# A change to a kernel

A Trainium2 kernel in raw Bass. Each change is traced through the code before it is run; then its result is given, and at the end why.

## The inputs

From the reference program:

~~~python
D_MODEL = 1024
BATCH = 1
SEQ = 256
DEPTH = 2
GRID_W = 64
CTX_LEN = 256
N_MOD = 6
EPS = 1e-6
D_CONV = D_MODEL // 2
CONV_WIDTH = 31
D_POOL = D_MODEL // 2
POOL_WINDOWS = (2, 4, 8, 16)
POOL_GROUP = D_POOL // len(POOL_WINDOWS)
EVEN_IN = 2 * D_CONV + D_POOL
EVEN_MIX = D_CONV + D_POOL
MLA_HEADS = 4
Q_LORA = D_MODEL // 4
KV_LORA = D_MODEL // 8
QK_NOPE = 128
QK_ROPE = 64
V_HEAD = 128
DIFF_HEADS = 4
DIFF_QK = 64
DIFF_V = 128
DIFF_QK_COLS = DIFF_HEADS * 2 * DIFF_QK
Q_COLS = Q_LORA + DIFF_QK_COLS
KV_COLS = KV_LORA + QK_ROPE + DIFF_QK_COLS + DIFF_HEADS * DIFF_V
ODD_IN = Q_COLS + KV_COLS
ODD_MIX = MLA_HEADS * V_HEAD + DIFF_HEADS * DIFF_V
MLA_SCALE = (QK_NOPE + QK_ROPE) ** -0.5
DIFF_SCALE = DIFF_QK ** -0.5
ROPE_BASE = 10000.0
Q_BLOCK = 128
N_EXPERTS = 32
N_GROUPS = 8
EXPERTS_PER_GROUP = N_EXPERTS // N_GROUPS
TOP_K = 2
D_EXPERT = 256
N_EVEN = (DEPTH + 1) // 2
N_ODD = DEPTH // 2
kernel_name = "hybrid_conv_pool_mla_diffattn_moe_dit"
~~~

The reference program's inputs, by name, type and shape:

~~~text
x: float32 [1, 256, 1024]
c: float32 [1, 1024]
ctx: float32 [1, 256, 1024]
c_ctx: float32 [1024]
mod_w: float32 [2, 1024, 6144]
mod_b: float32 [2, 6144]
norm_g: float32 [2, 2, 1024]
even_w_in: float32 [1, 1024, 1536]
conv_dw_w: float32 [1, 31, 512]
conv_dw_b: float32 [1, 512]
conv_ln_g: float32 [1, 512]
conv_ln_b: float32 [1, 512]
pool_w: float32 [1, 4, 128, 128]
pool_scale: float32 [1, 512]
even_w_out: float32 [1, 1024, 1024]
odd_w_in: float32 [1, 1024, 1984]
mla_g_cq: float32 [1, 256]
mla_w_uq: float32 [1, 256, 768]
mla_g_ckv: float32 [1, 128]
mla_w_ukv: float32 [1, 128, 1024]
qk_g_mla: float32 [1, 2, 192]
qk_g_diff: float32 [1, 2, 64]
diff_lambda: float32 [1, 4, 64]
diff_sub_g: float32 [1, 128]
odd_w_out: float32 [1, 1024, 1024]
router_w: float32 [1024, 32]
router_b: float32 [32]
moe_w_gate: float32 [2, 32, 1024, 256]
moe_w_up: float32 [2, 32, 1024, 256]
moe_w_down: float32 [2, 32, 256, 1024]
~~~

## The kernel

This version passes the check below. Parts that the changes do not touch are left out, as marked.

~~~python
from contextlib import ExitStack
import math
import numpy as np
import concourse.bass as bass
from concourse import mybir
P = 128
D = 1024
KC = D // P
NT = 4
HALF = 256
TOK = 512
N_MOD = 6
# ... lines 13 to 17 left out
GROUPS = 8
# ... lines 19 to 26 left out
STEPS = 2 * GROUPS
# ... lines 28 to 36 left out
def moe_plan(layer):
# ... lines 38 to 40 left out
    return tokens // P, c, over, GROUPS * c + over
CONST = {}
_at = 0
for _name, _w in (("ident", 128), ("lower", 128), ("ones", 1), ("iota64", 128), ("iota128", 128), ("sel", 4), ("sel32", 32), ("tok", 4), ("iota", 32),
# ... lines 45 to 49 left out
def constants():
# ... lines 51 to 60 left out
    put("sel", (r[:, None] // 64 == np.arange(4)[None, :] // 2) & (r[:, None] % 32 == np.arange(4)[None, :] % 2))
# ... lines 62 to 89 left out
    for u in range(STEPS):
        out += [("gu", L, 2 * u), ("gu", L, 2 * u + 1)]
        if u:
            out.append(("down", L, u - 1))
    return out + [("down", L, STEPS - 1)]
def stream_plan():
    def pair(L, v):
        return [("mod", L, v, h) for h in (0, 1)]
    out = pair(0, 0) + pair(0, 1)
# ... lines 99 to 107 stand in the diff
    for v in (2, 3, 4, 5):
        out += pair(1, v)
    out += [("wout", 1, h) for h in (0, 1)]
    return out + expert_units(1)
def slot_plan(stream):
# ... lines 113 to 119 stand in the diff
        if u in early:
            return 0, early.index(u)
        if u in LATER:
            return 2, LATER.index(u)
        return 1, held[at]
    for n, u in enumerate(stream):
        expert = u[0] in ("gu", "down")
        if n > where_second and (not expert or WORK_SLOT not in free):
            free.sort(key=order)
        if expert and WORK_SLOT not in free:
            late = [at for at in free if stream[held[at]][0] == "wout" or stream[held[at]][:3] == ("mod", 1, 5)]
# ... lines 131 to 135 left out
        if not expert and WORK_SLOT in free:
            free = [at for at in free if at not in LENT]
        if n > RING and all(stream[held[at]] in early or stream[held[at]][0] == "wout" for at in free if at in held) and len(free) == RING:
            free.sort(key=lambda at: early.index(stream[held[at]]) if stream[held[at]] in early else len(early) + held[at])
        at = free.pop(0)
        free.append(at)
        last = held.get(at)
        if last is not None and at >= RING and stream[last][1] != u[1]:
            last = None
# ... lines 145 to 151 stand in the diff
def generator_kernel(nc, a, out):
    STREAM = stream_plan()
    where = {u: n for n, u in enumerate(STREAM)}
    PLACES = slot_plan(STREAM)
    with ExitStack() as ctx:
        def sb(name, shape, dt=F32):
            return ctx.enter_context(nc.sbuf_tensor(name, shape, dt))
        sems = {}
        def sem(name):
            if name not in sems:
                sems[name] = ctx.enter_context(nc.semaphore(name))
            return sems[name]
# ... lines 164 to 168 left out
        mods = sb("mods", [P, 2, N_MOD, KC, 2])
# ... lines 170 to 177 left out
        MR = sb("MR", [P, 2, 512])
        rows = MR[:, 0, 0:384].rearrange("p (b d) -> p b d", b=3)
# ... lines 180 to 182 left out
        bank = [ctx.enter_context(nc.psum_tensor(f"bank{i}", [P, 512], F32)) for i in range(8)]
        xa = nc.dram_tensor("x_rows", (TOK, D), F32, kind="Internal").ap()
        HALVES = "t (h c) -> (t h) c"
        def C(name, lo=0, hi=None):
            s, e = CONST[name]
            return cst[:, s + lo:(e if hi is None else s + hi)]
        ident = C("ident")
# ... lines 190 to 227 left out
        def load_sources(u):
            n = where[u]
            if u[0] == "mod":
# ... lines 231 to 233 left out
            if u[0] == "wout":
                return whole(n, a["wout_pack"][2 * u[1] + u[2]])
            if u[0] == "oin":
# ... lines 237 to 247 left out
            base = used[0]
            r = {}
            for name, w in (("score", nt * 32), ("biased", nt * 32), ("hl", nt * 16 * 2), ("m12", nt * 8 * 3), ("gs", nt * 8),
                            ("gm", nt), ("G", nt * 8 + 8), ("sel4", nt * 8), ("w4", nt * 8), ("wsum", nt), ("winv", nt),
                            ("sc1", nt * 8), ("rank", nt), ("q", nt), ("m", nt), ("tile", nt), ("isov", nt), ("tmp", nt * 2), ("ov", 8),
                            ("excl", 8), ("posf", nt), ("gov", 8)):
                r[name] = cut(w)
            used[0] = base
            return r
        ITEMS = ([("ckv", t, 0) for t in range(4)] + [("ql", t, 0) for t in (2, 3)]
# ... lines 258 to 264 stand in the diff
        UNITS = [(0, 2 * a + b, t) for a in range(2) for t in range(2) for b in range(2)] + [(1, h, t) for h in range(4) for t in range(2)]
        def score_bank(i, m):
            return 2 * (i % 2) + (m if UNITS[i][0] else i // 2 % 2)
        wk = WORK
        big = wk[:, 0:1024]
        onehot = wk[:, 1024:1536]
        brhs = wk[:, 1536:1536 + 4 * 132]
        cwt = wk[:, 2048:2048 + 44]
        msk = wk[:, 2092:2092 + 22]
        HE = [wk[:, 1024 + 256 * i:1280 + 256 * i] for i in (0, 1)]
# ... lines 275 to 279 left out
        ROW_GATES = [GB[:, 1, 0:512], GB[:, 1, 512:1024], MR[:, 0, :], MR[:, 1, :]]
# ... lines 281 to 300 left out
        LNS = hT[:, 0:4, :]
        stats = cut(24)
        mv = cut(8)
        lrs = cut(4)
        class Chain:
            def __init__(self, eng, name):
                self.eng, self.s, self.n = eng, sem(name), 0
            def __call__(self, ins):
                self.n += 1
# ... lines 310 to 315 stand in the diff
                [B[:, 3072 + 512 * h:3584 + 512 * h] for h in (0, 1)], [wk[:, 512 * h:512 * h + 512] for h in (0, 1)]]
        SUM_STEPS = {6: 2, 7: 1, 8: 3, 9: 1, 11: 9, 13: 9, 14: 5}
        def freed(n):
            u = STREAM[n]
            if u[0] == "mod" and u[1:3] in SUMMED:
                return "sum_done", 4 * TAPS + 2 * KC * SUMMED.index(u[1:3]) + KC * (u[3] + 1)
            if u[0] == "mod":
                return "mod_mm", MOD_PAIRS.index(u[1:3]) + 1
            if u[0] == "win":
                return ("glu_mm", 4 * u[1] + 4) if u[1] < 2 else ("pool_mm", 4)
            if u[0] == "wout":
                return "out_mm", 8 * u[1] + (u[2] + 1) * (4, 2)[u[1]]
            if u[0] == "oin":
# ... lines 329 to 367 left out
        OUTT = [[hw[:, 3072:3584], MR[:, 0, :]], [wk[:, 1024:1536], wk[:, 1536:2048]]]
# ... lines 369 to 371 left out
        NORMED = ("kd", "ckv", "ql", "qd", "qm", "kvm")
        BLOCKS = {"kd": 4, "qd": 4, "ckv": 1, "ql": 2, "qm": 3, "kvm": 3}
        def project_pe(pe, loaded, sum_columns):
            def source(i):
# ... lines 376 to 381 left out
                if kind in OIN:
                    lo, hi = OIN[kind]
                    n = where[("oin", kind)]
                    if t == (2 if kind in ("ql", "qd") else 0):
# ... lines 386 to 389 left out
                else:
                    n = where[("lora",)]
                    lora = pieces(n)[0]
                    if kind == "kvm" and t == 0 and p == 0:
                        loaded(pe, n)
                        pe.wait_ge(sem("cols"), sum(it[0] in ("ckv", "ql") for it in ITEMS))
# ... lines 396 to 428 left out
        def attention_pe(pe, sum_rows):
# ... lines 430 to 478 left out
            pe.wait_ge(sem("mod_cols"), 9)
# ... lines 480 to 490 left out
        def attention_scalar(act, gate_rows):
            def cols(i):
# ... lines 493 to 502 left out
                elif kind == "qd":
                    ins = act.activation(qdT[:, :, tq], four, ACT.Copy)
                elif kind == "ckv":
                    ins = act.activation(ckvT[:, tk], src[:, 0:P], ACT.Identity, scale=par[:, R_GCKV:R_GCKV + 1])
                elif kind == "ql":
# ... lines 508 to 516 left out
            for i, (kind, t, p) in enumerate(ITEMS):
# ... lines 518 to 532 left out
                else:
                    w = {"kd": 512, "qd": 512, "ckv": 192, "ql": 256, "qm": 384}[kind]
# ... lines 535 to 582 left out
            gate_rows("a1", (1,), (2, 3))
        def moe_scalar(act, L, gate_rows, hcols, experts):
            nt, c, over, ntile = moe_plan(L)
            score = routing(L)["score"]
            if L == 0:
                act.wait_ge(sem("logit_parts"), 2)
                act.activation(MR[:, 0, 0:HALF], bank[0][:, 0:HALF], ACT.Copy).then_inc(sem("logit_rows"), 1)
            act.wait_ge(sem("logit_parts"), (3, 5)[L])
            act.activation(MR[:, 0, nt * P - HALF:nt * P], bank[1][:, 0:HALF], ACT.Copy).then_inc(sem("logit_rows"), 1)
# ... lines 592 to 610 left out
            for h in range(2):
# ... lines 612 to 615 left out
                else:
                    for k in range(4):
                        ins = act.activation(HG[1][0][:, 4 * h + k, :], bank[7 - 7 * h][:, ST * k:ST * k + ST], ACT.Identity,
                                             bias=mods[:, 1, 3, 4 * h + k, 1:2], scale=gsc[:, 1, 1, 4 * h + k, 1:2])
# ... lines 620 to 626 left out
        def second_tile(eng, L, g):
            return eng.value_load(smalli[0:1, 40 + g:41 + g], min_val=0, max_val=1)
# ... lines 629 to 631 left out
        def turned_by(L, g):
            return (GROUPS - 1) * L + g
# ... lines 634 to 657 left out
        def overflow_pe(pe, L):
            n = overflow_count(pe, L)
            with pe.If(n > 0):
                pe.wait_ge(sem("y_used_0"), GROUPS * (L + 1))
# ... lines 662 to 698 left out
        def overflow_vector(dve, L):
            c = moe_plan(L)[1]
            n = overflow_count(dve, L)
            with dve.If(n > 0):
# ... lines 703 to 705 left out
                with dve.Fori(0, n) as j:
# ... lines 707 to 724 left out
                    else:
                        dve.tensor_tensor(by_half(HG[1][0]), turned_halves(), by_half(gsc[:, 1, 1, :, 1:2].to_broadcast([P, KC, ST])), ALU.mult).then_inc(sem("over_t11"), 1)
                        dve.wait_ge(sem("over_t11"), 4 * j + 1)
                        dve.tensor_tensor(HG[1][0], HG[1][0], mods[:, 1, 3, :, 1:2].to_broadcast([P, KC, ST]), ALU.add).then_inc(sem("over_hg1"), 1)
# ... lines 729 to 757 left out
        def overflow_pool(pool, L, n):
            c = moe_plan(L)[1]
            with pool.If(n > 0):
                with pool.Fori(0, n) as j:
# ... lines 762 to 765 left out
                    grp = pool.value_load(smalli[0:1, bass.ds(j + 26, 1)], min_val=0, max_val=GROUPS - 1)
# ... lines 767 to 785 left out
        def nth(tag):
            return ("a0", "m0", "a1", "m1").index(tag)
        def gates_before(tag):
            return {"a0": 0, "r0": 4, "m0": 8, "a1": 10, "m1": 12}[tag]
        def ht_before(tag, i):
            return {"a0": (0, 0), "m0": (16, 16), "a1": (28, 20), "m1": (36, 28)}[tag][i]
        RAW_BANKS = ((4, 6), (5, 7))
        LAST_BANKS = (4, 6, 7, 1)
        shifted = MR[:, 1, 256:256 + EXPERTS]
        shift_rows = MR[0:2, 1, 288:288 + EXPERTS]
        rws = MR[:, 1, 0:KC * EXPERTS].rearrange("p (k e) -> p k e", k=KC)
# ... lines 797 to 804 left out
        def _(sp):
            def load(n, pairs):
                at, before, last = PLACES[n]
                if last is not None:
                    s, v = freed(last)
                    if s in ("gu_done", "down_done"):
                        expert_slot_freed(sp, STREAM[last][1], s, v)
# ... lines 812 to 846 left out
            def save_rows(L):
                sp.wait_ge(sem("x_added"), (8, 20)[L])
                for j, t in enumerate(x_tiles(f"m{L}")):
                    sp.dma_start(xa[j * P:(j + 1) * P, :], X[:, t, :]).then_inc(sem("x_saved"), 16)
            sp.dma_start(rows[96:128, 0, :], a["norm_g"].rearrange("i n (c p) -> (i n c) p", p=P)).then_inc(sem("rows_in"), 16)
            sp.dma_start(rows[0:96, 0, :], a["mod_b"].rearrange("i (v p) -> (i v) p", p=P)).then_inc(sem("rows_in"), 16)
            sp.dma_start(rows[0:124, 1, :], a["conv_dw_w"][0].rearrange("t (c p) -> (t c) p", p=P)).then_inc(sem("rows_in"), 16)
            for n, u in enumerate(STREAM):
                if n == 1:
# ... lines 856 to 862 stand in the diff
                    for t in range(NT):
                        sp.dma_start(X[:, t, :], xa[t * P:(t + 1) * P, :]).then_inc(sem(("x_in", "x_back")[t // 2]), 16)
                load(n, load_sources(u) if u[0] not in ("gu", "down") else expert_sources(u[1], u[2], n, u[0]))
            sp.wait_ge(sem("x_saved"), 96)
        @block.tensor
        def _(pe):
            pe.wait_ge(sem("rows_in"), 16 * 14)
            pe.wait_ge(sem("const_in"), 16)
            pe.transpose(bank[7][:, 0:128], rows[:, 0, :], ident)
# ... lines 872 to 877 left out
            def mod_multiply(i):
                if i:
                    pe.wait_ge(sem("mod_rows"), i)
                for h in (0, 1):
                    loaded(pe, where[("mod",) + MOD_PAIRS[i] + (h,)])
                    mm = mod_part(i, MOD_BANK[i], range(4 * h, 4 * h + 4))
                    if i == 0 and h == 0:
                        busy(5, 12)
                mm.then_inc(sem("mod_mm"), 1)
            def mod_part(i, b, ks):
                for k in ks:
                    for h in (0, 1):
                        at = 64 * h + 32 * (k % 2)
                        w = columns(where[("mod",) + MOD_PAIRS[i] + (k // 4,)], 1024 * (k % 4) + 512 * h, 512)
# ... lines 892 to 902 stand in the diff
                mod_turn(i)
            def sum_columns(j):
                pe.wait_ge(sem("mod_cols"), 8)
                pe.wait_ge(sem("sum_done"), 4 * TAPS + 2 * KC * (j + 1))
                for k in range(KC):
                    mm = pe.matmul(bank[7][:, 16 * j + 2 * k:16 * j + 2 * k + 2], SUMS[j][k // 4][:, P * (k % 4):P * (k % 4) + P],
                                   C("ones").to_broadcast([P, 2]), start=True, stop=True)
                mm.then_inc(sem("mod_turned"), 1)
            def sum_rows():
                pe.wait_ge(sem("sum_done"), 4 * TAPS + 2 * KC)
                pe.wait_ge(sem("exp_done"), len(UNITS))
                for h in range(2):
                    pe.matmul(bank[2 + h][:, :], C("ones").to_broadcast([P, P]), SUMS[0][h], start=True, stop=True).then_inc(sem("gate_mms"), 1)
            def sum_moe_rows():
                pe.wait_ge(sem("sum_done"), 4 * TAPS + 8 * KC)
                pe.wait_ge(sem("gate_rows"), gates_before("a1") + 1)
                for h in range(2):
                    mm = pe.matmul(bank[2][ST * h:ST * h + ST, :], C("ones").to_broadcast([P, ST]), SUMS[3][h], start=True, stop=True)
                mm.then_inc(sem("gate_mms"), 1)
            def turn_pair(tag, i, ks):
                pe.wait_ge(sem("xs"), 4 * nth(tag) + 2 * i + 2)
                for k in ks:
                    u = KC * i + k
                    if u >= 4:
                        pe.wait_ge(sem(f"ht_{k % 2}"), ht_before(tag, k % 2) + u // 2 - 1)
                    for j in range(2):
                        mm = pe.transpose(bank[u % 4][:, j * P:(j + 1) * P], XS[tag[0]][:, 2 * i + j, k * P:(k + 1) * P], ident)
                    mm.then_inc(sem("turned"), 1)
            def spread_last():
                def products(tiles):
                    for n, (t, h) in enumerate(SPREAD):
                        half = slice(ST * h, ST * h + ST)
# ... lines 935 to 943 stand in the diff
                    products(1)
                pe.nop()
            def turn_raw(L, j):
                pe.wait_ge(sem("x_added"), (7, 19)[L] + j)
                for h in range(2):
                    if j == 1 and h == 1:
                        pe.wait_ge(sem("logit_rows"), (1, 4)[L])
                    for k in range(4):
                        mm = pe.transpose(bank[RAW_BANKS[j][h]][:, k * P:(k + 1) * P], X[:, 2 + j, 512 * h + k * P:512 * h + (k + 1) * P], ident)
                    mm.then_inc(sem("raw_turned"), 1)
            def shift_row(L):
                for k in range(KC):
                    mm = pe.matmul(bank[7][0:2, 0:EXPERTS], mods[:, L, 3, k, :], rw[:, k, :], start=k == 0, stop=k == KC - 1)
# ... lines 957 to 966 left out
            def gates(tag, L, v, streams, banks):
                n = 0
                for s in streams:
                    for h in range(2):
                        for c in range(4):
                            mm = pe.matmul(bank[banks[n]][:, c * P:(c + 1) * P],
                                           mods[:, L, v, 4 * h + c, s:s + 1].to_broadcast([P, P]), ident, start=True, stop=True)
                        mm.then_inc(sem("gate_mms"), 1)
                        n += 1
            def moe_gates(banks):
                for n, col in enumerate((mods[:, 0, 5, :, 0:1], gdiff.unsqueeze(2))):
# ... lines 978 to 983 left out
            def row_gates(banks):
                cols = (gsc[:, 0, 1, :, 0:1], gsc_diff.unsqueeze(2), mods[:, 0, 3, :, 0:1], shift_diff.unsqueeze(2))
# ... lines 986 to 992 left out
            def project_out(L, lhs, tiles):
                for h in range(2):
                    n = where[("wout", L, h)]
# ... lines 996 to 1006 left out
            def route(L):
# ... lines 1008 to 1012 left out
                def turn_logits(n, b, tiles):
                    pe.wait_ge(sem("logit_rows"), n)
                    for j, t in enumerate(tiles):
                        mm = pe.matmul(bank[b][:, j * 32:j * 32 + 32], MR[:, 0, t * P:(t + 1) * P], C("sel32"), start=True, stop=True)
# ... lines 1017 to 1047 left out
                    h_rows(range(2, 4))
                pe.wait_ge(sem("groups"), L + 1)
                G = routing(L)["G"]
                n8 = 8 * nt + 8
                pe.matmul(bank[5][:, 0:n8], C("lower"), G[:, 0:n8], start=True, stop=False)
                for s in range(nt):
                    mm = pe.matmul(bank[5][:, 8 * s + 8:n8].rearrange("p (b g) -> p b g", g=8), C("ones").to_broadcast([P, P]),
                                   G[:, 8 * s:8 * s + 8].unsqueeze(1).to_broadcast([P, nt - s, 8]), start=False, stop=s == nt - 1)
                mm.then_inc(sem("ranks"), 1)
                if L == 0:
# ... lines 1058 to 1064 stand in the diff
                        pe.wait_ge(sem("h2_rows"), 6 + 2 * h)
                    for k in range(4):
                        for t in range(nt):
                            at = 512 * h + P * k
                            mm = pe.matmul(bank[7 - 7 * h][:, w * k:w * k + w], X[:, 2 + t, at:at + P] if L else B[:, t * D + at:t * D + at + P],
                                           FIRST[:, w * t:w * t + w], start=t == 0, stop=t == nt - 1)
                    mm.then_inc(sem("first_mm"), 1)
            def slots(L):
                nt, c, over, ntile = moe_plan(L)
                pe.wait_ge(sem("onehot"), L + 1)
# ... lines 1075 to 1080 left out
            def experts(L):
                c = moe_plan(L)[1]
                G0, U0 = GROUPS * L, STEPS * L
# ... lines 1084 to 1156 left out
                for u in range(STEPS):
                    g, q = divmod(u, 2)
                    gate_up(u, 0, (lambda: turn_hidden(u - 1, 0)) if u else lambda: slots(L))
                    if u == 0 and c == 2:
                        pe.wait_ge(sem("slots_ready"), L + 1)
                        two = [second_tile(pe, L, g) for g in range(GROUPS)]
                    if q == 1:
# ... lines 1164 to 1169 left out
                        if g + 1 < GROUPS:
# ... lines 1171 to 1198 left out
            mod_multiply(0)
            turn_pair("a0", 0, range(KC))
            mod_turn(0)
            turn_pair("a0", 1, range(KC))
            mod(1)
# ... lines 1204 to 1228 left out
            mod_multiply(2)
            value_gate(2, 1)
            mod_turn(2)
            mod_multiply(3)
            value_gate(2, 0)
            mod_turn(3)
# ... lines 1235 to 1237 left out
            mod_multiply(4)
            pool_rows(1)
            pool_rows(2)
            mod_turn(4)
            pool_rows(3)
            mod_multiply(5)
            mod_turn(5)
            pe.wait_ge(sem("glu_done"), 4)
            pe.wait_ge(sem("mod_cols"), 3)
# ... lines 1247 to 1249 left out
            pe.wait_ge(sem("mod_cols"), 6)
# ... lines 1251 to 1253 left out
            def out_half(i, ks):
                h, j = divmod(i, NT)
                w = slot(where[("wout", 0, h)])
                loaded(pe, where[("wout", 0, h)])
# ... lines 1258 to 1265 left out
            pe.wait_ge(sem("gate_rows"), 4)
            for t in range(NT):
                for m in range(4):
                    mm = pe.transpose(bank[t][:, m * P:(m + 1) * P], CV[:, m, t * P:(t + 1) * P], ident)
                mm.then_inc(sem("ln_turned"), 1)
            out_half(2, range(4))
            mod_multiply(6)
            pe.wait_ge(sem("ln_rows"), 4)
            for m in range(4):
# ... lines 1275 to 1281 stand in the diff
                    out_half(i, range(4))
                for k in range(4, KC):
                    if i == 0:
                        pe.wait_ge(sem("mix_done"), k - 3)
                    if i == 7 and k == 6:
                        turn_pair("m0", 0, range(4))
# ... lines 1288 to 1293 stand in the diff
            for i in range(2):
                pe.wait_ge(sem(f"ht_{i}"), ht_before("m0", i) + 4)
            route(0)
# ... lines 1297 to 1305 stand in the diff
            project_pe(pe, loaded, sum_columns)
            attention_pe(pe, sum_rows)
            pe.wait_ge(sem("o_cols"), len(UNITS))
            project_out(1, lambda k, j: oT[:, k, j * P:(j + 1) * P], (2, 3))
            pe.wait_ge(sem("mod_cols"), 9)
            turn_raw(1, 0)
            shift_row(1)
            turn_raw(1, 1)
            route(1)
            experts(1)
            overflow_pe(pe, 1)
        @block.scalar
        def _(act):
# ... lines 1319 to 1327 left out
            def square_rows(tag, order):
                if tag == "a0":
                    act.wait_ge(sem("x_in"), 64)
                for j in order:
# ... lines 1332 to 1334 left out
                    if tag == "a1":
# ... lines 1336 to 1338 left out
            def mod_copy(i):
                act.wait_ge(sem("mod_mm"), i + 1)
                act.activation(MR[:, i % 2, :], bank[MOD_BANK[i]][:, :], ACT.Copy).then_inc(sem("mod_rows"), 1)
            def mod_columns(i):
                L, v = MOD_PAIRS[i]
                act.wait_ge(sem("mod_turned"), i + 1)
                for k in range(KC):
                    r, at = R_MODB + 48 * L + 8 * v + k, 4 * (k % 4) + 2 * (k // 4)
                    ins = act.activation(mods[:, L, v, k, :], bank[7][:, at:at + 2], ACT.Identity, bias=par[:, r:r + 1])
                ins.then_inc(sem("mod_cols"), 1)
            def hcols(tag, i, ks=range(0, KC, 2), banks=(0, 1, 2, 3)):
# ... lines 1350 to 1352 left out
                for k in ks:
# ... lines 1354 to 1357 left out
                    act.activation(hT[:, k, lo:hi], bank[banks[u % 4]][:, 0:HALF], ACT.Identity,
                                   bias=mods[:, L, v, k, s:s + 1], scale=gsc[:, L, n, k, s:s + 1]).then_inc(sem("ht_0"), 1)
# ... lines 1360 to 1377 left out
            def experts(L):
                c = moe_plan(L)[1]
                G0, U0 = GROUPS * L, STEPS * L
# ... lines 1381 to 1394 left out
                two = [second_tile(act, L, g) for g in range(GROUPS)] if c == 2 else None
# ... lines 1396 to 1421 left out
            mod_copy(0)
# ... lines 1423 to 1426 left out
            mod_copy(1)
            act.wait_ge(sem("gsc"), 1)
            act.wait_ge(sem("ht_0"), 8)
            for k in range(0, KC, 2):
                for s, lo, hi in stream_cols("a0"):
                    act.activation(hT[:, k, lo:hi], hT[:, k, lo:hi], ACT.Identity,
                                   bias=mods[:, 0, 0, k, s:s + 1], scale=gsc[:, 0, 0, k, s:s + 1]).then_inc(sem("ht_0"), 1)
# ... lines 1434 to 1444 left out
            mod_copy(2)
            glu_gate(2)
            mod_columns(2)
            mod_copy(3)
            mod_columns(3)
# ... lines 1450 to 1452 left out
            mod_copy(4)
            pool_in(1)
            pool_in(2)
            mod_columns(4)
            pool_in(3)
            mod_copy(5)
            mod_columns(5)
            act.wait_ge(sem("pooled"), 4)
            for g in range(4):
                act.wait_ge(sem("pool_mm"), 4 + g + 1)
                act.activation(mixT[:, 4 + g, :], bank[4 + g][:, :], ACT.Identity, scale=par[:, R_PSC + g:R_PSC + g + 1])\
                   .then_inc(sem("pool_out"), 1)
            gate_rows("a0", (0, 1), (0, 1, 2, 3))
            mod_copy(6)
            for m in range(4):
                act.wait_ge(sem("ln_turned"), NT + m + 1)
                if m >= 2:
                    act.wait_ge(sem("mix_done"), m - 1)
# ... lines 1471 to 1476 stand in the diff
            hcols("m0", 0, (4, 6))
            raw_cols(0, 0, 0)
            raw_cols(0, 0, 1)
            raw_cols(0, 1, 0)
# ... lines 1481 to 1487 stand in the diff
            moe_gate_rows(1, (2,))
            square_rows("m1", (0,))
            act.activation(lam[:, 6:7], lam[:, 2:3], ACT.Sigmoid)
            raw_cols(1, 0, 0)
            shift_row(1)
            raw_cols(1, 0, 1)
            raw_cols(1, 1, 0)
            square_rows("m1", (1,))
            moe_scalar(act, 1, moe_gate_rows, hcols, experts)
        def attention_vector(dve, link, mod_sum, sum_columns):
# ... lines 1498 to 1500 left out
            dve.wait_ge(sem("ht_1"), ht_before("a1", 1) + 8)
# ... lines 1502 to 1504 left out
            def rope(rows_, n, t, out_):
                r4 = rows_.rearrange("p (n a d) -> p n a d", n=n, a=2)
                cosb = C("cos", 32 * (t - 2), 32 * (t - 1)).unsqueeze(1).to_broadcast([P, 2 * n, 32])
                sinb = C("sin", 32 * (t - 2), 32 * (t - 1)).unsqueeze(1).to_broadcast([P, 2 * n, 32])
# ... lines 1509 to 1517 left out
            RUNS = {"kd": (8, 64), "qd": (8, 64), "ckv": (1, 128), "ql": (1, 256), "qm": (2, 192), "kvm": (2, 128)}
            def sums(i):
# ... lines 1520 to 1524 left out
                if kind == "ckv":
# ... lines 1526 to 1531 left out
            def rows_of(i):
# ... lines 1533 to 1539 left out
                if kind == "ckv":
# ... lines 1541 to 1555 left out
                if kind in ("kd", "qd"):
# ... lines 1557 to 1571 left out
            for i, (kind, t, p) in enumerate(ITEMS):
                if kind != "vd":
# ... lines 1574 to 1577 left out
                    if kind in ("kd", "qd"):
# ... lines 1579 to 1631 left out
        def _(dve):
# ... lines 1633 to 1638 left out
            dve.memset(PP[:, :, :, PADP + HALF:], 0.0).then_inc(sem("pads"), 1)
            dve.wait_ge(sem("pads"), 2)
            dve.wait_ge(sem("par_turned"), 1)
            dve.tensor_copy(par[:, 0:252], bank[7][:, 0:252])
            dve.tensor_copy(par[:, 256:294], bank[7][:, 256:294]).then_inc(sem("par_ready"), 1)
            dve.wait_ge(sem("par_ready"), 1)
            dve.wait_ge(sem("sig_done"), 1)
            tt(cs[:, :, 0:2].rearrange("p k s -> p s k"), csg.rearrange("p (s k) -> p s k", s=2),
               par[:, R_CCTX:R_CCTX + 16].rearrange("p (s k) -> p s k", s=2), ALU.mult).then_inc(sem("par_ready"), 1)
# ... lines 1648 to 1655 stand in the diff
                unit = where[("mod",) + SUMMED[j] + (k // 4,)]
                if n in (0, 6 * KC):
                    dve.wait_ge(sem("brow_in"), 96 if n else 80)
                if n % KC == 0:
                    loaded(dve, unit)
                if n >= 2:
                    dve.wait_ge(sem("sum_done"), 4 * TAPS + n - 1)
                w, c, acc = columns(unit, 1024 * (k % 4) + 512 * h, 512), cs[:, k, 1:2], SUMS[j][h]
                if k == 0 and j in (1, 2):
# ... lines 1665 to 1668 left out
            def sum_columns(j, n):
                r = R_MODB + 48 + 8 * (j + 2)
                dve.wait_ge(sem("mod_turned"), 7 + j + n)
                tt(mods[:, 1, j + 2:j + 2 + n, :, :].rearrange("p v k s -> p (v k) s"),
                   bank[7][:, 16 * j:16 * (j + n)].rearrange("p (k s) -> p k s", s=2),
                   par[:, r:r + 8 * n].unsqueeze(2).to_broadcast([P, 8 * n, 2]), ALU.add).then_inc(sem("mod_cols"), 1)
            def norm_scale(L, n):
                dve.wait_ge(sem("mod_cols"), (2, 5, 8, 9)[2 * L + n])
                g = par[:, R_NORM + 16 * L + 8 * n:R_NORM + 16 * L + 8 * n + 8]
                for s in range(2):
                    ins = dve.scalar_tensor_tensor(out=gsc[:, L, n, :, s], in0=mods[:, L, 3 * n + 1, :, s], scalar=1.0, in1=g, op0=ALU.add, op1=ALU.mult)
                ins.then_inc(sem("gsc"), 1)
            def scaled(tag, j):
                t = x_tiles(tag)[j]
                dve.wait_ge(sem("rstd"), 4 * nth(tag) + j + 1)
                ts(XS[tag[0]][:, t, :], X[:, t, :], rstd[:, t:t + 1], None, ALU.mult).then_inc(sem("xs"), 1)
            def norm_rows(tag):
                L, n, v = norm_of(tag)
# ... lines 1687 to 1694 stand in the diff
                L, n, v = norm_of(tag)
                dve.wait_ge(sem("gsc"), 2 * L + n + 1)
                s, lo, hi = stream_cols(tag)[i]
                for k in ks:
                    u = KC * i + k
                    dve.wait_ge(sem("turned"), 16 * nth(tag) + u + 1)
                    ts(hT[:, k, lo:hi], bank[u % 4][:, 0:HALF], gsc[:, L, n, k, s:s + 1], mods[:, L, v, k, s:s + 1],
                       ALU.mult, ALU.add).then_inc(sem("ht_1"), 1)
            def raw_weights(L):
# ... lines 1704 to 1725 left out
            def add_out(L, streams):
                nj = 2 * len(streams)
                dve.wait_ge(sem("gate_rows"), gates_before(f"a{L}") + 2 * len(streams))
                for h in range(2):
                    for j in range(nj):
                        i = h * nj + j
                        last = i == 2 * nj - 1
                        if i >= 2:
                            dve.wait_ge(sem("x_added"), 16 * L + i - 1 + last)
# ... lines 1735 to 1739 left out
                        if last:
# ... lines 1741 to 1747 left out
            def route(L):
# ... lines 1749 to 1769 left out
                link(tt(v8(m2), v8(m1), C("gdown").unsqueeze(1).to_broadcast([P, nt, 8]), ALU.mult))
# ... lines 1771 to 1776 left out
                link(ts(gid, r["gm"], -float(c), float(GROUPS * c), ALU.mult, ALU.add))
# ... lines 1778 to 1787 left out
                if L == 0:
                    ins = tt(FIRST[:, 0:nt * ST * c].rearrange("p (t s) -> p t s", t=nt), C("iota128", 0, ST * c).unsqueeze(1).to_broadcast([P, nt, ST * c]),
                             place.unsqueeze(2).to_broadcast([P, nt, ST * c]), ALU.is_equal)
                else:
                    for t in range(nt):
                        ins = ts(FIRST[:, ST * t:ST * t + ST], C("iota128", 0, ST), place[:, t:t + 1], rstd[:, 2 + t:3 + t], ALU.is_equal, ALU.mult)
# ... lines 1794 to 1801 left out
                link(tt(eq_.rearrange("p t e j -> p t (e j)"), eq_.rearrange("p t e j -> p t (e j)"),
                        C("tie").unsqueeze(1).to_broadcast([P, nt, 16]), ALU.mult))
# ... lines 1804 to 1813 left out
                dve.tensor_copy(vals[:, :, 0:1], C("tok", 0, nt).unsqueeze(2))
# ... lines 1815 to 1818 left out
                link(tt(big[:, 0:nt * nthr].rearrange("p (t s) -> p t s", t=nt), r["rank"].unsqueeze(2).to_broadcast([P, nt, nthr]),
                        C("thr", 0, nthr).unsqueeze(1).to_broadcast([P, nt, nthr]), ALU.is_ge))
                link(red(r["q"], big[:, 0:nt * nthr].rearrange("p (t s) -> p t s", t=nt), AX.X, ALU.add))
                link(dve.scalar_tensor_tensor(out=r["m"], in0=r["q"], scalar=-float(ST), in1=r["rank"], op0=ALU.mult, op1=ALU.add))
                tt(onehot[:, 0:nt * P].rearrange("p (t s) -> p t s", t=nt), C("iota64").unsqueeze(1).to_broadcast([P, nt, P]),
                   r["m"].unsqueeze(2).to_broadcast([P, nt, P]), ALU.is_equal)
                no = nthr - (c - 1)
                link(tt(big[:, 0:8 * no].rearrange("p (g s) -> p g s", g=8), totals.unsqueeze(2).to_broadcast([P, 8, no]),
                        C("thr", c - 1, nthr).unsqueeze(1).to_broadcast([P, 8, no]), ALU.is_gt))
                link(red(r["ov"], big[:, 0:8 * no].rearrange("p (g s) -> p g s", g=8), AX.X, ALU.add))
                link(tt(big[:, 0:64].rearrange("p (g j) -> p g j", g=8), C("before").rearrange("p (g j) -> p g j", g=8),
# ... lines 1830 to 1840 left out
                link(tt(mask, C("iota", 0, ntile).unsqueeze(1).to_broadcast([P, nt, ntile]),
# ... lines 1842 to 1847 left out
                link(tt(big[:, 0:8 * over].rearrange("p (j g) -> p j g", g=8), r["excl"].unsqueeze(1).to_broadcast([P, over, 8]),
                        C("iota", 0, over).unsqueeze(2).to_broadcast([P, over, 8]), ALU.is_le))
                link(red(r["gov"][:, 0:over], big[:, 0:8 * over].rearrange("p (j g) -> p j g", g=8), AX.X, ALU.add))
                ts(smalli[:, 26:26 + over], r["gov"][:, 0:over], float(GROUPS - 1), None, ALU.min)
                dve.tensor_copy(smalli[:, 33:34], r["excl"][:, 7:8])
                dve.wait_ge(sem("slots"), L + 1)
                if L == 0:
                    dve.tensor_copy(last_tok, bank[6][:, GROUPS * c - c:GROUPS * c])
# ... lines 1856 to 1861 left out
                ts(smalli[:, 48:48 + ntile], bank[6][:, 0:ntile], 2.0, C("hoff"), ALU.mult, ALU.add).then_inc(sem("slots_ready"), 1)
            def experts(L):
                c = moe_plan(L)[1]
                G0, U0 = GROUPS * L, STEPS * L
# ... lines 1866 to 1881 left out
                def group_cols(g, s):
                    dve.wait_ge(sem(f"hg_turned_{s}"), turned_by(L, g))
                    if L == 1:
                        link(tt(by_half(HG[1][0]), turned_halves(), by_half(gsc[:, 1, 1, :, 1:2].to_broadcast([P, KC, ST])), ALU.mult))
                        tt(HG[1][0], HG[1][0], mods[:, 1, 3, :, 1:2].to_broadcast([P, KC, ST]), ALU.add).then_inc(sem("hg_0"), 1)
# ... lines 1887 to 1896 left out
                def out_rows(g, s):
                    gate = GM[0]
                    if G0 + g:
                        dve.wait_ge(sem(f"y_stored_{s}"), 16 * ((GROUPS - 1) * L + g))
# ... lines 1901 to 1907 left out
                    if L == 0 and g == GROUPS - 1:
# ... lines 1909 to 1911 left out
                def last_places():
                    for i in range(2):
                        dve.wait_ge(sem(f"hg_turned_{i}"), GROUPS - 1)
                    for i in range(2):
                        for t in range(NT):
                            ins = ts(LAST_HOT[i][:, t * P:t * P + P], C("iota128"), last_tok[:, i:i + 1], float(NOROW - t * P), ALU.subtract, ALU.is_equal)
                    link(ins)
                def late_second(g):
                    with dve.If(two[g] > 0):
                        out_rows(g, 1)
                    with dve.Else():
                        bump(dve, [("vector_chain", 1), ("y_used_1", 1)] + [("y_rows_1", 1)] * (g < GROUPS - 1))
# ... lines 1924 to 1927 left out
                two = [second_tile(dve, L, g) for g in range(GROUPS)] if c == 2 else None
                for u in range(STEPS):
# ... lines 1930 to 1933 left out
                    if L == 1 and q == 0 and g + 1 < GROUPS:
# ... lines 1935 to 1946 left out
                    if L == 0 and q == 0 and g + 1 < GROUPS:
                        scaled_rows(g + 1, 0)
                    if q == 1 and g + 1 < GROUPS:
# ... lines 1950 to 1958 left out
                out_rows(GROUPS - 1, 0)
                if c == 2:
                    late_second(GROUPS - 1)
# ... lines 1962 to 1967 left out
            mod_columns(0)
            mod_columns(1)
            norm_scale(0, 0)
            dve.wait_ge(sem("gsc"), 1)
            dve.wait_ge(sem("ht_1"), 8)
            for k in range(1, KC, 2):
                for s, lo, hi in stream_cols("a0"):
                    ts(hT[:, k, lo:hi], hT[:, k, lo:hi], gsc[:, 0, 0, k, s:s + 1], mods[:, 0, 0, k, s:s + 1],
# ... lines 1976 to 1998 left out
                dve.wait_ge(sem("ln_turned"), t + 1)
                link(dve.bn_stats(stats[:, 6 * t:6 * t + 6], bank[t][:, :]))
                dve.bn_aggr(mv[:, 2 * t:2 * t + 2], stats[:, 6 * t:6 * t + 6]).then_inc(sem("ln_stats"), 1)
            dve.wait_ge(sem("ln_rstd"), 1)
            for t in range(NT):
                ts(LNS[:, t, :], bank[t][:, :], mv[:, 2 * t:2 * t + 1], lrs[:, t:t + 1], ALU.subtract, ALU.mult).then_inc(sem("ln_rows"), 1)
            dve.wait_ge(sem("mod_cols"), 6)
            tt(gdiff, mods[:, 0, 5, :, 1], mods[:, 0, 5, :, 0], ALU.subtract)
            for m in range(4):
# ... lines 2008 to 2014 stand in the diff
            raw_weights(0)
            add_out(0, (0, 1))
            hcols("m0", 0, (5, 7))
            raw_logits(0)
            route(0)
            experts(0)
            overflow_vector(dve, 0)
            for n, (t, h) in enumerate(SPREAD):
                dve.wait_ge(sem("ln_turned"), 2 * NT + n + 1)
# ... lines 2024 to 2026 left out
            norm_rows("a1")
            attention_vector(dve, link, mod_sum, sum_columns)
            norm_scale(1, 1)
# ... lines 2030 to 2036 left out
        def _(pool):
            link = Chain(pool, "pool_chain")
            pool.dma_start(cst[:, :], a["const"][:, 0:NCONST - 4 * HALF]).then_inc(sem("const_in"), 16)
            def power(dst, src, n, scale, name):
                link(pool.tensor_scalar(dst, src, scale, EPS, ALU.mult, ALU.add))
                pool.tensor_tensor(dst, dst, C("half", 0, 1).to_broadcast([P, n]), ALU.pow).then_inc(sem(name), 1)
# ... lines 2043 to 2059 left out
            def experts(L):
                nt, c, over, ntile = moe_plan(L)
                pool.wait_ge(sem("slots_ready"), L + 1)
                def store(g):
                    for s in range(c):
                        pool.wait_ge(sem(f"y_rows_{s}"), (GROUPS - 1) * L + g + 1)
                        put_new(pool, L, YO[s], 48 + g * c + s).then_inc(sem(f"y_stored_{s}"), 16)
                def take_group(g):
                    for s in range(c):
                        if g > 2:
                            pool.wait_ge(sem(f"y_rows_{s}"), (GROUPS - 1) * L + g - 2)
# ... lines 2071 to 2075 left out
                for g in range(GROUPS - 1 + L):
                    store(g)
                    if g + 3 < GROUPS:
                        take_group(g + 3)
                for s in range(c):
                    pool.wait_ge(sem(f"y_stored_{s}"), 16 * (GROUPS - 1 + GROUPS * L))
# ... lines 2082 to 2104 left out
                    src, k = dst, 2 * k
                dst = TA if src is not TA else TB
                s3 = mixT[:, g, :].rearrange("p (s t) -> p s t", s=2)
                link(pool.tensor_tensor(dst[:, :, 0:HALF], src[:, :, PADP - w // 2:PADP - w // 2 + HALF],
                                        invcnt[:, g * HALF:(g + 1) * HALF].unsqueeze(1).to_broadcast([P, 2, HALF]), ALU.mult))
                pool.tensor_tensor(s3, dst[:, :, 0:HALF], PP[:, g, :, PADP:PADP + HALF], ALU.subtract).then_inc(sem("pooled"), 1)
            pool.wait_ge(sem("ln_stats"), NT)
            link(pool.tensor_scalar(lrs[:, :], mv.rearrange("p (t a) -> p a t", a=2)[:, 1], EPS, None, ALU.add))
            pool.tensor_tensor(lrs[:, :], lrs[:, :], C("half", 0, 1).to_broadcast([P, 4]), ALU.pow).then_inc(sem("ln_rstd"), 1)
# ... lines 2114 to 2120 stand in the diff
                if kind == "vd":
                    continue
                c = count(i, NORMED)
                n = {"kd": 8, "qd": 8, "ckv": 1, "ql": 1, "qm": 2, "kvm": 2}[kind]
                w = {"kd": 64, "qd": 64, "ckv": 128, "ql": 256, "qm": 192, "kvm": 192}[kind]
                pool.wait_ge(sem("ssq_ready"), c + 1)
                r = rs[:, 8 * (c % 2):8 * (c % 2) + n]
                power(r, ssq[:, 8 * (c % 2):8 * (c % 2) + n], n, 1.0 / w, "rs_ready")
            pool.wait_ge(sem("cols_turned"), count(99, NORMED))
# ... lines 2130 to 2173 left out
~~~

## The check

Each version is built for the chip and then run in the instruction-level simulator with its race detector on. The run must end, and the outputs must be finite and agree with the reference within bounds. A version can fail by a data race, a semaphore race, a deadlock, NaN or inf, wrong values, a read of memory that it has not written, or a refusal by the build. The simulator fills memory that was never written with NaN and refuses most reads of bytes that still belong to an earlier tile.

## Change 1, to the kernel above

~~~diff
--- before.py
+++ after.py
@@ -99,9 +99,8 @@
     out += [("win", j) for j in range(3)]
     for v in (2, 3, 4, 5):
         out += pair(0, v)
-    out += [("wout", 0, 0)] + pair(1, 0) + [("wout", 0, 1)]
+    out += [("wout", 0, 0)] + pair(1, 0) + pair(1, 1) + [("wout", 0, 1)]
     out += expert_units(0)
-    out += pair(1, 1)
     for kind in OIN:
         out.append(("oin", kind))
     out.append(("lora",))
@@ -113,7 +112,7 @@
     places, held, free = [], {}, list(range(RING))
     early = [("mod", 0, 0, 0), ("mod", 0, 0, 1), ("mod", 0, 1, 0), ("mod", 0, 1, 1), ("win", 0), ("mod", 0, 2, 0), ("mod", 0, 2, 1),
              ("mod", 0, 3, 0), ("mod", 0, 3, 1), ("win", 1), ("mod", 0, 4, 0), ("mod", 0, 4, 1), ("win", 2), ("mod", 0, 5, 0), ("mod", 0, 5, 1),
-             ("mod", 1, 0, 0), ("mod", 1, 0, 1)]
+             ("mod", 1, 0, 0), ("mod", 1, 0, 1), ("mod", 1, 1, 0), ("mod", 1, 1, 1)]
     where_second = stream.index(("lora",))
     def order(at):
         u = stream[held[at]]
@@ -145,7 +144,7 @@
         places.append((at, sum(p[0] == at for p in places), last))
         held[at] = n
     return places
-LATER = [("mod", 1, 1, 0), ("mod", 1, 1, 1), ("oin", "ckv"), ("oin", "ql"), ("mod", 1, 2, 0), ("mod", 1, 2, 1), ("oin", "qd"),
+LATER = [("oin", "ckv"), ("oin", "ql"), ("mod", 1, 2, 0), ("mod", 1, 2, 1), ("oin", "qd"),
          ("mod", 1, 3, 0), ("mod", 1, 3, 1), ("oin", "kd"), ("mod", 1, 4, 0), ("mod", 1, 4, 1), ("oin", "vd"), ("lora",),
          ("mod", 1, 5, 0), ("mod", 1, 5, 1), ("wout", 1, 0), ("wout", 1, 1)]
 OIN = {"ckv": (768, 960), "ql": (0, 256), "kd": (960, 1472), "qd": (256, 768), "vd": (1472, 1984)}
@@ -258,7 +257,7 @@
                  + [("kd", 0, 0), ("qd", 2, 0), ("kd", 1, 0), ("qd", 3, 0), ("kd", 2, 0), ("vd", 0, 0), ("kd", 3, 0)]
                  + [("vd", t, 0) for t in (1, 2, 3)]
                  + [("kvm", t, p) for t in range(4) for p in (0, 1)] + [("qm", t, p) for t in (2, 3) for p in (0, 1)])
-        MOD_BANK = (6, 6, 6, 6, 6, 6, 7, 6)
+        MOD_BANK = (6, 6, 6, 6, 6, 6, 7, 7)
         PBANK = (0, 1, 4, 5)
         VBANK = (5, 7)
         PLAIN = 8
@@ -310,6 +309,8 @@
                 ins.then_inc(self.s, 1)
                 self.eng.wait_ge(self.s, self.n)
         block = ctx.enter_context(nc.Block())
+        def mod_at(i):
+            return 16 * (i == 7)
         MOD_PAIRS = [u[1:3] for u in STREAM if u[0] == "mod" and u[3] == 0]
         SUMMED = [(1, 2), (1, 3), (1, 4), (1, 5)]
         SUMS = [[MR[:, h, :] for h in (0, 1)], [B[:, 2048 + 512 * h:2560 + 512 * h] for h in (0, 1)],
@@ -856,7 +857,7 @@
                     for i in range(NT):
                         tokens = a[("ctx", "x")[i // 2]][0].rearrange("(i p) d -> i p d", p=P)
                         sp.dma_start(X[:, i, :], tokens[i % 2]).then_inc(sem("x_in"), 16)
-                if u == ("mod", 1, 1, 0):
+                if u == ("oin", "ckv"):
                     done, v = freed(max(i for i in range(n) if PLACES[i][0] == X_SLOT))
                     expert_slot_freed(sp, 0, done, v)
                     sp.wait_ge(sem("moe_done"), 1)
@@ -892,11 +893,11 @@
                         mm = pe.matmul(bank[b][at:at + 32, :], cs[:, k, :], w, start=k < 2, stop=k >= KC - 2)
                 return mm
             def mod_turn(i):
-                pe.wait_ge(sem("mod_rows"), i + 1)
+                pe.wait_ge(sem("mod_rows"), 8 if i >= 6 else i + 1)
                 if i:
-                    pe.wait_ge(sem("mod_cols"), i)
+                    pe.wait_ge(sem("mod_cols"), min(i, 6))
                 for c in range(4):
-                    mm = pe.matmul(bank[7][:, 4 * c:4 * c + 4], MR[:, i % 2, c * P:(c + 1) * P], C("sel"), start=True, stop=True)
+                    mm = pe.matmul(bank[7][:, mod_at(i) + 4 * c:mod_at(i) + 4 * c + 4], MR[:, i % 2, c * P:(c + 1) * P], C("sel"), start=True, stop=True)
                 mm.then_inc(sem("mod_turned"), 1)
             def mod(i):
                 mod_multiply(i)
@@ -935,9 +936,9 @@
                         for i in range(tiles):
                             mm = pe.matmul(bank[SPREAD_BANKS[n]][:, :], LAST_HOT[i][half, t * P:t * P + P], YO[i][half, :], start=i == 0, stop=i == tiles - 1)
                         mm.then_inc(sem("ln_turned"), 1)
+                last = second_tile(pe, 0, GROUPS - 1)
                 for i in range(2):
                     pe.wait_ge(sem(f"y_used_{i}"), GROUPS)
-                last = second_tile(pe, 0, GROUPS - 1)
                 with pe.If(last > 0):
                     products(2)
                 with pe.Else():
@@ -1058,7 +1059,7 @@
                     h_rows(range(4, 8))
                     row_gates((1, 3, 4, 6))
                 pe.wait_ge(sem("first_hot"), L + 1)
-                pe.wait_ge(sem("mod_cols"), (7, 9)[L])
+                pe.wait_ge(sem("mod_cols"), (8, 9)[L])
                 w = ST * c
                 for h in range(2):
                     if L == 0:
@@ -1275,7 +1276,7 @@
                 for t in range(NT):
                     mm = pe.transpose(bank[m][:, t * P:(t + 1) * P], LNS[:, t, m * P:(m + 1) * P], ident)
                 mm.then_inc(sem("ln_turned"), 1)
-            mod_turn(6)
+            mod_multiply(7)
             for i in range(8):
                 if i >= 3:
                     pe.wait_ge(sem("out_used"), i - 2)
@@ -1288,6 +1289,9 @@
                         shift_row(0)
                     mm = out_half(i, (k,))
                 mm.then_inc(sem("out_mm"), 1)
+                if i == 0:
+                    mod_turn(6)
+                    mod_turn(7)
             turn_pair("m0", 0, range(4, KC))
             turn_raw(0, 0)
             turn_raw(0, 1)
@@ -1297,9 +1301,7 @@
             experts(0)
             overflow_pe(pe, 0)
             spread_last()
-            turn_pair("a1", 0, range(4))
-            mod(7)
-            turn_pair("a1", 0, range(4, KC))
+            turn_pair("a1", 0, range(KC))
             turn_pair("a1", 1, range(KC))
             for i in range(2):
                 pe.wait_ge(sem(f"ht_{i}"), ht_before("a1", i) + 8)
@@ -1471,6 +1473,7 @@
                 gb = dict(bias=par[:, R_LNB + m:R_LNB + m + 1], scale=par[:, R_LNG + m:R_LNG + m + 1])
                 act.activation(mixT[:, m, :], bank[m][:, :], ACT.Identity, **gb)
                 act.activation(SGL[m % 2], bank[m][:, :], ACT.Sigmoid, **gb).then_inc(sem("sig_done"), 1)
+            mod_copy(7)
             square_rows("m0", range(3))
             hcols("m0", 0, (0, 2))
             shift_row(0)
@@ -1481,7 +1484,6 @@
             square_rows("m0", (3,))
             moe_scalar(act, 0, moe_gate_rows, hcols, experts)
             square_rows("a1", range(4))
-            mod_copy(7)
             hcols("a1", 0)
             hcols("a1", 1)
             attention_scalar(act, gate_rows)
@@ -1648,8 +1650,8 @@
             def mod_columns(i):
                 L, v = MOD_PAIRS[i]
                 r = R_MODB + 48 * L + 8 * v
-                dve.wait_ge(sem("mod_turned"), i + 1)
-                tt(mods[:, L, v, :, :].rearrange("p (h c) s -> p h c s", h=2), bank[7][:, 0:16].rearrange("p (c h s) -> p h c s", c=4, h=2),
+                dve.wait_ge(sem("mod_turned"), 8 if i >= 6 else i + 1)
+                tt(mods[:, L, v, :, :].rearrange("p (h c) s -> p h c s", h=2), bank[7][:, mod_at(i):mod_at(i) + 16].rearrange("p (c h s) -> p h c s", c=4, h=2),
                    par[:, r:r + 8].rearrange("p (h c) -> p h c", h=2).unsqueeze(3).to_broadcast([P, 2, 4, 2]), ALU.add).then_inc(sem("mod_cols"), 1)
             def mod_sum(n):
                 j, k, h = n // (2 * KC), n // 2 % KC, n % 2
@@ -1687,8 +1689,6 @@
                 if tag == "a1":
                     for j in range(4):
                         scaled(tag, j)
-                    mod_columns(7)
-                    norm_scale(1, 0)
                 for i in range(2):
                     hcols(tag, i, range(1, KC, 2))
             def hcols(tag, i, ks):
@@ -2008,7 +2008,9 @@
                 dve.wait_ge(sem("sig_done"), m + 6)
                 tt(mixT[:, m, :], mixT[:, m, :], SGL[m % 2], ALU.mult).then_inc(sem("mix_done"), 1)
             mod_columns(6)
+            mod_columns(7)
             norm_scale(0, 1)
+            norm_scale(1, 0)
             dve.wait_ge(sem("gsc"), 2)
             tt(gsc_diff, gsc[:, 0, 1, :, 1], gsc[:, 0, 1, :, 0], ALU.subtract)
             tt(shift_diff, mods[:, 0, 3, :, 1], mods[:, 0, 3, :, 0], ALU.subtract)
@@ -2114,7 +2116,6 @@
             add_out(0, (0, 1, 2, 3))
             experts(0)
             rstd_of("a1")
-            pool.wait_ge(sem("mod_turned"), 8)
             link(pool.memset(MR[:, :, :], 0.0))
             pool.dma_start(MR[0:1, :, :].rearrange("p a d -> p (a d)"), a["mod_b"][1:2, 2 * D:3 * D]).then_inc(sem("brow_in"), 16)
             for i, (kind, t, p) in enumerate(ITEMS):
~~~

### Trace

1. The diff, in order.
- The stream moves `pair(1, 1)` from after `expert_units(0)` to before `("wout", 0, 1)`.
- `early` gains both halves of (1,1) and `LATER` loses them.
- `MOD_BANK[7]` goes from 6 to 7, and `mod_at` gives column 16 for i == 7, else 0.
- The reload of X on the SP queue is keyed on `("oin", "ckv")`.
- `mod_turn` waits `mod_rows` 8 for i of 6 or 7, caps its `mod_cols` wait at 6, and writes at `mod_at(i)`.
- `spread_last` moves a `second_tile` load ahead of the `y_used` waits.
- PE's `mod_cols` wait in `route` becomes 8 for L = 0.
- `mod_turn(6)` becomes `mod_multiply(7)`, and turns 6 and 7 follow output part 0. `mod(7)` disappears from the a1 part.
- ScalarE's `mod_copy(7)` moves before `square_rows("m0", ...)`.
- VectorE's `mod_columns` waits 8 for both and reads its own columns. `mod_columns(7)` and `norm_scale(1, 0)` move forward.
- Pool loses `wait_ge(sem("mod_turned"), 8)` before the MR memset.

2. Indices. `MOD_PAIRS` comes from the stream's half-0 units: (0,0) to (0,5), (1,0), (1,1), then (1,2) onwards. Index 6 remains (1,0) and 7 remains (1,1). `freed` for (1,1) still gives `mod_mm` 8.

3. Does the new product overwrite bank 7 while product 6 is being copied? `mod_multiply(7)` starts with `pe.wait_ge(sem("mod_rows"), i)`, value 7. The seventh increment is attached to `mod_copy(6)`, the ACTIVATE that reads bank 7, so the read has ended. The four partition strips at 0, 32, 64 and 96 restart by `start=k < 2`, k = 0 and 1 for each h. The strips are separate quadrants, so one strip's start does not clear another's bits under the Trainium skill's PSUM page.

4. MR halves. `mod_copy(6)` fills `MR[:, 0, :]` and `mod_copy(7)` fills `MR[:, 1, :]`. The last earlier PE reader of half 1 is `mod_turn(5)`, which precedes `mod_multiply(7)` on PE. `mod_copy(7)` waits `mod_mm` 8, and matmuls complete in program order, so half 1 is free of that reader. Half 0 still waits for `mod_turn(6)`. Who writes it meanwhile? `OUTT[0]` includes `MR[:, 0, :]`, and its use belongs to `add_out`, which VectorE runs after `mod_columns(7)`. `raw_weights(0)`, the likely writer of `rws` in half 1, comes later too.

5. Turns. Both wait `mod_rows` 8, so bank 7's second product has been copied before `mod_turn(6)` clobbers it. Turn 6 writes columns 0:16 and turn 7 writes 16:32. Each consists of single start/stop products with nothing open; clearing bits leaves the data of columns 0:16. VectorE waits `mod_turned` 8 before reading either, so PE is never writing bank 7 during its reads. That answers the collision question. Without the capped waits turn 7 would need `mod_cols` 7, which needs turn 7; `min(i, 6)` avoids exactly that cycle.

6. Can the chain stall? PE needs `mix_done` 4 to finish part 0. VectorE produces it before `mod_columns(6)`, waiting `sig_done` up to 9. ScalarE produces those in the m loop, before `mod_copy(7)`. `mod_copy(7)` needs `mod_mm` 8, issued before PE's output loop. PE then takes part 0, turn 6 and turn 7, giving `mod_turned` 8; VectorE goes on to `add_out`. PE first waits `out_used` at i = 3, value 1, after the turns. No cycle here.

7. Does an open output group sit in bank 7? The bank choice of `out_half` is left out. The waits start at i = 3 with value i - 2, which indicates three rotating banks, and `out_half(2)` was already open while product 6 used bank 7. The LN transposes use 0 to 3. Part 3 begins after the turns in any case.

8. `shift_row(0)` writes bank 7 at i = 7, k = 6. By then PE has passed `out_used` 5, and `turn_pair("m0", ...)` has waited `xs` 6. `add_out(0, ...)` follows both `mod_columns` on VectorE, so the reads of 0:32 have ended.

9. Counters. `mod_cols` is 6 after VectorE's own wait for 6, then 7 and 8. `norm_scale(0, 1)` asks for 5 and `norm_scale(1, 0)` for 8, which has just been issued. `gsc` goes 1, 2, 3. The following wait for 2 guards `gsc[:, 0, 1]`, written by the second increment, in order on one engine. a1's `hcols` waits 3 and `norm_scale(1, 1)` brings 4. Later `mod_turned` uses begin at 9, as `7 + j + n` with j = 1 and n = 1. PE's wait for 8 in `route(0)` is satisfiable.

10. Slots for loads. The added units come before `("wout", 0, 1)`, so can `wout` wait on a user that needs `wout`? The sorted order prefers the oldest entry of `early`; modulation pairs up to (1,1) and the windows are all consumed before part 4, the first user of `wout` half 1. `("wout", 0, 0)` sorts last. Without the `early` additions, (1,1) would break the `all(...)` test; it is included. PE consumes (1,1) in `mod_multiply(7)` before part 4, matching stream order. Afterwards the expert loads may wait `mod_mm` 8, already reached.

11. Reload of X. `("oin", "ckv")` is now the first unit after layer 0's experts, the position `("mod", 1, 1, 0)` had. Its `max(...)` still finds layer 0's last user of `X_SLOT`. The rotation phase behind the experts changes by two entries; the lines defining lent slots are left out. `freed` protects each ordinary reuse, but this leaves some uncertainty about a shifted placement.

12. Removed Pool wait. Its use was to protect `mod_turn(7)`'s read of MR. That read now ends before VectorE's `mod_columns(7)`, far before `slots_ready`, for which Pool's `experts(0)` waits. Other MR users include the logits and row gates; PE's logit reads feed routing and so `slots_ready`. Gate rows feed the grouped rows that the experts consume, and Pool waits through `y_rows` and `y_stored`. `rstd_of("a1")` further follows ScalarE's squares. The old waiter is thus covered by older chains.

13. a1. Joining the two `turn_pair` parts keeps `xs` and the `ht` waits for u >= 4. ScalarE's `hcols("a1", 0)` no longer follows a copy, and `gsc` 3 exists long before. VectorE's four `scaled` calls supply `xs`, then `hcols` drains. No wait remains on a mod product here.

14. `second_tile(pe, 0, GROUPS - 1)` reads `smalli` column 47. PE has passed `slots_ready` 1 in `experts(0)`, and layer 1 does not rewrite that column. Reading earlier returns the same value.

15. Weighing. No printed line yields a fault. The riskiest new access is `mod_turn(6)` overwriting bank 7 just after the second product; `pe.wait_ge(sem("mod_rows"), 8 if i >= 6 else i + 1)` closes it. The remaining doubt is the altered slot rotation in unprinted lines. The forecast is a pass.

Verdict before the run: it passes the check (chance of passing: 80 in 100).

### Result

The version passed the check. It also gave the right result on a Trainium2 chip.

## Why change 1 passed

A near version failed with a data race:

~~~text
PsumBankConflict: PSUM bank conflict (core 0): DVE READ(bank7) and the earlier PE WRITE(bank7) both use PSUM bank 7, partitions 0-31, and nothing orders them: the earlier instruction is PE instruction #371 and engine DVE is only synchronized with PE instructions through #367.
Prior Instruction I-882 :  PE Matmult out=[dt.float32@bank7_set+28:[[512, 128], [1, 4]]] in=[dt.float32@cst_set+513:[[822, 128], [1, 4]], dt.float32@MR_set+896:[[1024, 128], [1, 128]]] start_tensor_calc=True stop_tensor_calc=True tile_size=(128, 128) tile_position=(0, 0)  update:S[mod_turned]++1
[cut]
~~~

From that version to this one:

~~~diff
--- before.py
+++ after.py
@@ -1651,5 +1651,5 @@
                 L, v = MOD_PAIRS[i]
                 r = R_MODB + 48 * L + 8 * v
-                dve.wait_ge(sem("mod_turned"), i + 1)
+                dve.wait_ge(sem("mod_turned"), 8 if i >= 6 else i + 1)
                 tt(mods[:, L, v, :, :].rearrange("p (h c) s -> p h c s", h=2), bank[7][:, mod_at(i):mod_at(i) + 16].rearrange("p (c h s) -> p h c s", c=4, h=2),
                    par[:, r:r + 8].rearrange("p (h c) -> p h c", h=2).unsqueeze(3).to_broadcast([P, 2, 4, 2]), ALU.add).then_inc(sem("mod_cols"), 1)
~~~

The easiest place to break is PSUM bank 7, where `mod_turn(6)` and `mod_turn(7)` now run back to back on PE. Columns 0:16 take turn 6 and columns 16:32 take turn 7, but disjoint columns do not help. The Trainium skill's PSUM page says two engines may not use one bank and quadrant at the same time, even at different addresses.

Turn 7 cannot be held back by `mod_columns(6)`, because `pe.wait_ge(sem("mod_cols"), min(i, 6))` asks only for 6. So VectorE must hold off until both turns have ended, and `8 if i >= 6 else i + 1` does that.

The near version waited `i + 1`, which is 7 for `mod_columns(6)`. Its message fits exactly. The write at `bank7_set+28` is turn 7 with c = 3, since 16 + 12 = 28, and it reads `MR_set+896`, which is 512 + 384. VectorE was synchronized through #367, four matmuls before #371, so through turn 6 only. The differing line is the only one changed between the two versions.

The other side also holds: both turns wait `mod_rows` 8, so `mod_copy(7)` has read the second product before turn 6 overwrites it.

The trace in hindsight. The forecast was right. Step 5 decided it: VectorE waits `mod_turned` 8 before reading either column range, and the near version's race is the case it excludes. No step that the verdict rests on is false. In step 9, `n = 1` stands on a left-out call and is doubtful: `norm_scale(1, 1)` waits `mod_cols` 9 and reads `mods[:, 1, 4]`, which points to one VectorE call with j = 1 and n = 2, hence a wait for `mod_turned` 10. The later increments on PE still start at 9, so the count holds. Step 15 named the `mod_rows` line as the riskiest access's guard. That guard is needed too, but the demonstrated race is kept out by the `mod_turned` wait of step 5. Step 7's three rotating output banks, step 10's sort order, step 11's shifted slots and step 12's chains through the gate rows rest in part on left-out lines. The pass settles the slot doubt of step 11 for this version, in the simulator's check and in the right result on the chip.

To carry over. When two products are packed into separate columns of one PSUM bank and issued back to back, check that the first reader on another engine waits for the last write into that bank, not only for the write of its own columns.
